# A change to a kernel

A Trainium2 kernel in Tile for eight cores. Each change is traced through the code before it is run; then its result is given, and at the end why.

## The inputs

From the reference program:

~~~python
D_MODEL = 1024
BATCH = 1
SEQ = 1024
DEPTH = 2
GRID_W = 64
NUM_MIXERS = 2
HEAD_DIM = 64
MIX_WIDTH = D_MODEL
A_HEADS = MIX_WIDTH // HEAD_DIM
A_WIN_ROWS = 8
A_WIN_COLS = 16
B_Q_HEADS = MIX_WIDTH // HEAD_DIM
B_KV_HEADS = 4
B_QBLK = 128
ROPE_THETA = 10000.0
ROPE_SECTION = HEAD_DIM // 2
PLE_DIM = 256
NORM_EPS = 1e-6
kernel_name = "hybrid_natten_gqa_axial_rope_encoder"
_drawn_inputs = setup_float32
def setup_float32(seed: int = 0) -> dict:
    key = jax.random.key(0)
    ks = jax.random.split(key, 16)
    n_a = (DEPTH + NUM_MIXERS - 1) // NUM_MIXERS
    n_b = DEPTH // NUM_MIXERS
    kv_w = B_KV_HEADS * HEAD_DIM
    b_in_w = 2 * MIX_WIDTH + 2 * kv_w
    nrm = lambda k, shape, fan: jax.random.normal(k, shape, jnp.float32) * (fan ** -0.5)
    gain = lambda k, shape: 1.0 + 0.05 * jax.random.normal(k, shape, jnp.float32)
    return {
        "x": jax.random.normal(ks[0], (BATCH, SEQ, D_MODEL), jnp.float32),
        "p": jax.random.normal(ks[1], (DEPTH, BATCH, SEQ, PLE_DIM), jnp.float32),
        "norm_g": gain(ks[2], (DEPTH, D_MODEL)),
        "a_w_in": nrm(ks[3], (n_a, D_MODEL, 4 * MIX_WIDTH), D_MODEL),
        "a_rpb": 0.1 * jax.random.normal(ks[4], (n_a, A_HEADS, 2 * A_WIN_ROWS - 1, 2 * A_WIN_COLS - 1), jnp.float32),
        "a_w_out": nrm(ks[5], (n_a, MIX_WIDTH, D_MODEL), MIX_WIDTH),
        "b_w_in": nrm(ks[6], (n_b, D_MODEL, b_in_w), D_MODEL),
        "b_q_norm": gain(ks[7], (n_b, HEAD_DIM)),
        "b_k_norm": gain(ks[8], (n_b, HEAD_DIM)),
        "b_w_out": nrm(ks[9], (n_b, MIX_WIDTH, D_MODEL), MIX_WIDTH),
        "ple_norm_g": gain(ks[10], (DEPTH, D_MODEL)),
        "ple_w_gate": nrm(ks[11], (DEPTH, D_MODEL, D_MODEL), D_MODEL),
        "ple_w_proj": nrm(ks[12], (DEPTH, PLE_DIM, D_MODEL), PLE_DIM),
        "final_norm_g": gain(ks[13], (D_MODEL,)),
    }
def setup_float32(seed=0):
    import zlib
    import numpy as np
    out = dict(_drawn_inputs(seed))
    spreads = {}
    factors = {'norm_g': 7.064, 'a_rpb': 8.0, 'b_q_norm': 8.0, 'b_k_norm': 8.0, 'ple_norm_g': 122.44}
    for name, (base, spread) in spreads.items():
        noise = np.random.default_rng([zlib.crc32(name.encode()), seed]).standard_normal(out[name].shape)
        drawn = base * np.exp(spread * noise) if base else spread * noise
        out[name] = __import__('jax').numpy.asarray(drawn.astype(out[name].dtype))
    for name, factor in factors.items():
        out[name] = (out[name] * factor).astype(out[name].dtype)
    return out
def setup_inputs():
    return {k: jnp.asarray(v).astype(jnp.bfloat16) for k, v in setup_float32(0).items()}
~~~

## The kernel

This version passes the check below. Parts that the changes do not touch are left out, as marked.

~~~python
import numpy as np
import ml_dtypes
from concourse import mybir, bass
from concourse.libnrt import logical_to_physical_core_id, get_dma_mask_from_physical, CoreAddress
F32 = mybir.dt.float32
F32R = mybir.dt.float32r
F16 = mybir.dt.float16
BF16 = mybir.dt.bfloat16
ALU = mybir.AluOpType
ACT = mybir.ActivationFunctionType
AX = mybir.AxisListType
EPS = 1e-6
G8 = [list(range(8))]
NEG = 30000.0
def input_shard_spec():
    return {}
def to_rank0(arm):
    me = logical_to_physical_core_id(arm.logical, arm.node_id_4)
    ph = logical_to_physical_core_id(arm.logical - arm.logical % 8, arm.node_id_4)
    ca = CoreAddress.from_physical(ph)
    return ca.pnc, ca.rid, get_dma_mask_from_physical(me, ph)
def host_tables():
# ... lines 23 to 36 left out
    flip = np.kron(np.eye(2), np.eye(64)[::-1])
    consts = np.concatenate([eye, flip, cm, (cm - 1.0) * NEG], 1).astype(ml_dtypes.bfloat16)
    return rope, consts
def kernel(tc, ins, outs):
    nc = tc.nc
    out = outs[0]
    x = ins["x"][0]
    rope_np, consts_np = host_tables()
    rope_d = nc.inline_tensor(rope_np)
    consts_d = nc.inline_tensor(consts_np)
    rpb_pad = nc.dram_tensor("rpb_pad", [1088], BF16)
    pid = nc.sync.partition_id()
    own = bass.ds(pid * 128, 128)
    def pool(name, **kw):
        c = tc.sbuf_pool(name=name, bufs=1, **kw)
        return c, c.__enter__()
    wpc, wp = pool("wts")
    def ppool(name):
        c = tc.psum_pool(name=name, bufs=1)
        return c, c.__enter__()
    def bank(pl, tag, bufs, dt=F32, nb=1):
        return pl.tile([128, nb * 2048 // (4 if dt in (F32, F32R) else 2)], dt, name="pt_" + tag, tag=tag, bufs=bufs)
    def half(n):
        return slice(n * 512, (n + 1) * 512)
    cst = wp.tile([128, 384], BF16, name="cst")
    nc.scalar.dma_start(out=cst[:], in_=consts_d[:, :])
    idb, flip, cm01, cmneg = cst[:, 0:128], cst[:, 128:256], cst[:, 256:320], cst[:, 320:384]
    idh = wp.tile([128, 128], F16, name="idh")
    mhalf = wp.tile([128, 16], F32, name="mhalf")
    nc.gpsimd.memset(mhalf[:], -0.5)
    kTa = wp.tile([128, 8, 4, 128], F16, name="kTa")
    qTa = wp.tile([128, 16, 128], F16, name="qTa")
    Mz = wp.tile([128, 16, 66], BF16, name="Mz")
    Vl = wp.tile([128, 4, 65], F16, name="Vl")
    one2 = float(np.array([1.0, 1.0], np.float16).view(np.float32)[0])
    f32v = lambda a: a.bitcast(F32)
    nc.gpsimd.memset(f32v(kTa[64:128].rearrange("p a b c -> p (a b c)")), 0.0)
    nc.gpsimd.memset(f32v(kTa[64:65].rearrange("p a b c -> p (a b c)")), one2)
    nc.gpsimd.memset(f32v(qTa[64:128].rearrange("p a b -> p (a b)")), 0.0)
    nc.gpsimd.memset(f32v(Mz[:].rearrange("p a b -> p (a b)")), 0.0)
    nc.gpsimd.memset(Vl[:, :, 64:65], 1.0)
    aqc, aq = pool("aq", side="right")
    qT = aq.tile([128, 2, 1024], F32R, name="qT")
    nc.gpsimd.memset(qT[64:128, 0].bitcast(F32), 0.0)
    nc.gpsimd.memset(qT[0:64, 1].bitcast(F32), 0.0)
    kT = aq.tile([128, 1024], F32R, name="kT")
    V = aq.tile([128, 8, 2, 65], F16, name="V")
    nc.gpsimd.memset(V[:, :, :, 64:65], 1.0)
    G = aq.tile([128, 8, 128], F32, name="G")
    Bt = aq.tile([128, 2, 24 * 64], BF16, name="Bt")
    ogT = aq.tile([128, 8, 128], F16, name="ogT")
    rstd = wp.tile([128, 8], F32, name="rstd")
    hrstd = wp.tile([128, 8], F32, name="hrstd")
    ogr = wp.tile([128, 8, 128], F16, name="ogr")
    pac, pa = pool("pa")
    p1c, p1 = ppool("psA")
    x_sb = pa.tile([128, 8, 1024], BF16, name="x_sb")
    wb = pa.tile([128, 8, 4, 128], BF16, name="wb")
    wr = pa.tile([128, 8, 4, 128], F32R, name="wr")
    hT = pa.tile([128, 8, 1024], F32R, name="hT")
    def ld_x(t, e):
        e.dma_start(out=x_sb[:, t, :], in_=x[t * 128:(t + 1) * 128, :])
    def ld_w(s):
        nc.sync.dma_start(out=wb[:, :, s, :], in_=ins["a_w_in"][0].rearrange("(k p) n -> p k n", p=128)[:, :, bass.ds(pid * 128 + s * 1024, 128)])
    gts = wp.tile([128, 4, 8], BF16, name="gts")
    def ld_g(i, g_):
        nc.scalar.dma_start(out=gts[:, i, :], in_=g_.rearrange("(k p) -> p k", p=128), allow_slow_non_contiguous=True)
    ld_x(0, nc.sync)
    ld_x(1, nc.sync)
    ld_x(2, nc.scalar)
    ld_x(3, nc.scalar)
    ld_g(0, ins["norm_g"][0])
    ld_w(0)
    ld_w(1)
    for t in range(4, 8):
        ld_x(t, nc.sync)
    ld_w(2)
    ld_w(3)
    gA = wp.tile([128, 8], F32, name="gA")
    nc.gpsimd.tensor_copy(gA[:], gts[:, 0, :])
    nc.gpsimd.tensor_copy(idh[:], idb)
    flat = ins["a_rpb"][0].rearrange("h a b -> h (a b)")
    nc.sync.dma_start(out=rpb_pad[64:64 + 930].rearrange("(h c) -> h c", h=2), in_=flat[bass.ds(pid * 2, 2), :])
    nc.sync.dma_start(out=rpb_pad[0:64], in_=flat[0, 0:64])
    nc.sync.dma_start(out=rpb_pad[994:1088], in_=flat[0, 0:94])
    xo = wp.tile([128, 1024], BF16, name="xo")
    nc.sync.dma_start(out=xo[:], in_=x[own, :])
    Ur = pa.tile([128, 2, 14, 64], BF16, name="Ur")
    for h in range(2):
        for qr in range(2):
            base = 64 + 465 * h + (-6 - qr + 7) * 31 + 15 - 63
            nc.sync.dma_start(out=Ur[qr * 64:qr * 64 + 64, h], in_=bass.AP(rpb_pad, base, [[1, 64], [31, 14], [1, 64]]))
    wout = wp.tile([128, 8, 1024], BF16, name="wout", tag="wo")
    wpj, po, wg = [], [], []
    def load_ple(i):
        wpj.append(wp.tile([128, 2, 1024], BF16, name="wpj%d" % i))
        po.append(wp.tile([128, 256], BF16, name="po%d" % i))
        nc.sync.dma_start(out=wpj[i][:], in_=ins["ple_w_proj"][i].rearrange("(k p) n -> p k n", p=128))
        nc.sync.dma_start(out=po[i][:], in_=ins["p"][i, 0][own, :])
    def load_wg(i, tag):
        wg.append(wp.tile([128, 8, 1024], BF16, name="wg%d" % i, tag=tag))
        nc.sync.dma_start(out=wg[i][:], in_=ins["ple_w_gate"][i].rearrange("(k p) n -> p k n", p=128))
    load_ple(0)
    nc.sync.dma_start(out=wout[:], in_=ins["a_w_out"][0].rearrange("(k p) n -> p k n", p=128))
    for i, g_ in enumerate([ins["ple_norm_g"][0], ins["norm_g"][1], ins["ple_norm_g"][1]]):
        nc.sync.dma_start(out=gts[:, i + 1, :], in_=g_.rearrange("(k p) -> p k", p=128), allow_slow_non_contiguous=True)
    load_wg(0, "wg")
    tab = wp.tile([128, 128], F32, name="tab")
    nc.sync.dma_start(out=tab[:], in_=rope_d[own, :])
    qkg = wp.tile([128, 2, 64], BF16, name="qkg")
    nc.sync.dma_start(out=qkg[:, 0], in_=ins["b_q_norm"][0].partition_broadcast(128))
    nc.sync.dma_start(out=qkg[:, 1], in_=ins["b_k_norm"][0].partition_broadcast(128))
    gfin = wp.tile([128, 1024], BF16, name="gfin")
    nc.sync.dma_start(out=gfin[:], in_=ins["final_norm_g"][:].partition_broadcast(128))
    msc = tc.manual_schedule(engines={mybir.EngineType.PE, mybir.EngineType.Activation, mybir.EngineType.DVE})
    msc.__enter__()
    ss = pa.tile([128, 8], F32, name="ss")
    def x_tile(t):
        for kh in range(2):
            pt = bank(p1, "tp", 2, BF16)
            for j in range(4):
                nc.tensor.transpose(pt[:, j * 128:(j + 1) * 128], x_sb[:, t, (kh * 4 + j) * 128:(kh * 4 + j + 1) * 128], idb)
            dst = hT[:, kh * 4:kh * 4 + 4, t * 128:(t + 1) * 128]
            src = pt[:, 0:512].rearrange("p (a b) -> p a b", b=128)
            if kh == 0:
                nc.vector.tensor_copy(dst, src)
            else:
                nc.scalar.copy(dst, src)
    def ssq_tile(t):
        junk = pa.tile([128, 1024], BF16, name="junk", tag="junk%d" % (t % 2), bufs=1)
        if t % 2 == 0:
            nc.scalar.activation(out=junk[:], in_=x_sb[:, t, :], func=ACT.Square, accum_out=ss[:, t:t + 1])
        else:
            nc.vector.tensor_tensor_reduce(out=junk[:], in0=x_sb[:, t, :], in1=x_sb[:, t, :], scale=1.0, scalar=0.0,
                                           op0=ALU.mult, op1=ALU.add, accum_out=ss[:, t:t + 1])
    def wscale(k, s0, e):
        if e == 0:
            nc.vector.tensor_scalar(wr[:, k, s0:s0 + 2, :], wb[:, k, s0:s0 + 2, :], gA[:, k:k + 1], None, op0=ALU.mult)
        elif e == 1:
            nc.scalar.activation(out=wr[:, k, s0:s0 + 2, :], in_=wb[:, k, s0:s0 + 2, :], func=ACT.Copy, scale=gA[:, k:k + 1])
        else:
            nc.gpsimd.tensor_scalar(wr[:, k, s0:s0 + 2, :], wb[:, k, s0:s0 + 2, :], gA[:, k:k + 1], None, op0=ALU.mult)
    Rbc = pa.tile([128, 1024], F32, name="Rbc")
    pqk = {}
    def proj_qk(s, n):
        pq = bank(p1, "pq", 4)
        for k in range(8):
            nc.tensor.matmul(pq[:], lhsT=wr[:, k, s, :], rhs=hT[:, k, half(n)], start=(k == 0), stop=(k == 7))
        pqk[s, n] = pq
    idr = wp.tile([128, 128], F32R, name="idr")
    nc.gpsimd.tensor_copy(idr[:], idb)
    rhl = wp.tile([128, 2, 8], F32R, name="rhl")
    def rbc(n):
        rb = bank(p1, "tp", 2)
        for t in range(4):
            for u in range(2):
                nc.tensor.matmul(rb[:, t * 128:(t + 1) * 128], lhsT=rhl[:, u, n * 4 + t:n * 4 + t + 1].broadcast_to([128, 128]), rhs=idr[:], start=(u == 0), stop=(u == 1))
        nc.scalar.copy(Rbc[:, half(n)], rb[:])
    def evac_qk(s, n):
        for h in range(2 - s):
            r = slice(64 * h, 64 * h + 64) if s == 0 else slice(0, 128)
            dst = qT[r, h, half(n)] if s == 0 else kT[:, half(n)]
            nc.vector.scalar_tensor_tensor(out=dst, in0=pqk[s, n][r], scalar=(0.125, 1.0)[s], in1=Rbc[r, half(n)], op0=ALU.mult, op1=ALU.mult)
    def bias_tile(h):
        ur = Ur[:, h].rearrange("p a b -> p (a b)")
        be = Bt[:, h, 0:896].rearrange("p (a b) -> p a b", b=64)
        for n in range(2):
            up = bank(p1, "tp", 2)
            nc.tensor.matmul(up[:, 0:448], lhsT=flip, rhs=ur[:, n * 448:(n + 1) * 448], start=True, stop=True)
            nc.vector.tensor_tensor(out=be[:, n * 7:n * 7 + 7], in0=up[:, 0:448].rearrange("p (a b) -> p a b", b=64),
                                    in1=cm01.unsqueeze(1).broadcast_to([128, 7, 64]), op=ALU.mult)
        nc.gpsimd.tensor_tensor(out=be, in0=be, in1=cmneg.unsqueeze(1).broadcast_to([128, 14, 64]), op=ALU.add)
        nc.gpsimd.tensor_copy(Bt[:, h, 896:1536], Bt[:, h, 128:768])
        nc.gpsimd.memset(Bt[0:64, h, 896 + 512:1536], -NEG)
        nc.gpsimd.memset(Bt[64:128, h, 896:896 + 64], -NEG)
        nc.gpsimd.memset(Bt[64:128, h, 1536 - 64:1536], -NEG)
    pvs = {}
    def vg_mm(t):
        pv = pvs[t] = bank(p1, "sm" if t % 4 < 2 else "tp", 2)
        for k in range(8):
            nc.tensor.matmul(pv[:, 0:256], lhsT=hT[:, k, t * 128:(t + 1) * 128], rhs=wr[:, k, 2:4, :].rearrange("p a b -> p (a b)"), start=(k == 0), stop=(k == 7))
    def vg_ev(t):
        pv = pvs[t]
        nc.vector.tensor_scalar(V[:, t, :, 0:64], pv[:, 0:128].rearrange("p (h d) -> p h d", d=64), rstd[:, t:t + 1], None, op0=ALU.mult)
        th = aq.tile([128, 128], F32, name="th", tag="th", bufs=8)
        gs = aq.tile([128, 128], F32, name="gs", tag="gs", bufs=8)
        nc.scalar.activation(out=th[:], in_=pv[:, 128:256], func=ACT.Tanh, scale=hrstd[:, t:t + 1])
        nc.scalar.activation(out=gs[:], in_=pv[:, 128:256], func=ACT.Copy, scale=hrstd[:, t:t + 1])
        nc.gpsimd.tensor_tensor(out=th[:], in0=th[:], in1=gs[:], op=ALU.mult)
        nc.gpsimd.tensor_tensor(out=G[:, t, :], in0=th[:], in1=gs[:], op=ALU.add)
    def ple_pre(i, al):
        tp = al(BF16)
        pT = wp.tile([128, 2, 128], BF16, name="pT%d" % i)
        for k in range(2):
            nc.tensor.transpose(tp[:, k * 128:(k + 1) * 128], po[i][:, k * 128:(k + 1) * 128], idb)
        nc.scalar.copy(pT[:].rearrange("p a b -> p (a b)"), tp[:, 0:256])
        hp = wp.tile([128, 1024], F32, name="hp%d" % i, tag="hp")
        for n in range(2):
            pp = al(F32)
            for k in range(2):
                nc.tensor.matmul(pp[:], lhsT=pT[:, k, :], rhs=wpj[i][:, k, half(n)], start=(k == 0), stop=(k == 1))
            nc.scalar.mul(hp[:, half(n)], pp[:], 0.5)
        return hp
    def warm(n):
        wm = bank(p1, "sm", 2)
        for _ in range(n):
            nc.tensor.matmul(wm[:, 0:384], lhsT=idb, rhs=cst[:], start=True, stop=True)
    warm(6)
    for t in range(4):
        x_tile(t)
        if t < 3:
            warm(2)
    for k in range(4):
        wscale(k, 0, 0)
        wscale(k + 4, 0, 1)
    ssq_tile(0)
    ssq_tile(1)
    proj_qk(0, 0)
    x_tile(4)
    x_tile(5)
    ssq_tile(2)
    ssq_tile(3)
    proj_qk(1, 0)
    x_tile(6)
    x_tile(7)
    for k in range(8):
        wscale(k, 2, 2 if k < 4 else (k % 2))
    for t in range(4, 8):
        ssq_tile(t)
    tmp = wp.tile([128, 8], F32, name="rtmp")
    nc.gpsimd.tensor_scalar(tmp[:], ss[:], 1.0 / 1024, EPS, op0=ALU.mult, op1=ALU.add)
    nc.gpsimd.tensor_tensor(out=rstd[:], in0=tmp[:], in1=mhalf[:, 0:8], op=ALU.pow)
    nc.gpsimd.tensor_scalar(hrstd[:], rstd[:], 0.5, None, op0=ALU.mult)
    proj_qk(0, 1)
    proj_qk(1, 1)
    bias_tile(0)
    vg_mm(0)
    bias_tile(1)
    vg_mm(1)
    nc.vector.tensor_copy(rhl[:, 0], rstd[:])
    nc.vector.tensor_tensor(out=rhl[:, 1], in0=rstd[:], in1=rhl[:, 0], op=ALU.subtract)
    rbc(0)
    rbc(1)
    vg_ev(0)
    vg_ev(1)
    hp0 = None
    for t in range(2, 8):
        vg_mm(t)
        vg_ev(t)
        if t < 6:
            evac_qk((t - 2) % 2, (t - 2) // 2)
        if t == 5:
            hp0 = ple_pre(0, lambda dt: bank(p1, "pq", 4, dt))
    p1c.__exit__(None, None, None)
    pac.__exit__(None, None, None)
    bwc, bw = pool("bw")
    win = bw.tile([128, 8, 2560], BF16, name="win")
    Va = bw.tile([128, 8, 4, 65], F16, name="Va")
    wsrc = ins["b_w_in"][0].rearrange("(k p) n -> p k n", p=128)
    load_ple(1)
    for c0, c1 in ((1024, 1536), (0, 1024), (1536, 2560)):
        nc.sync.dma_start(out=win[:, :, c0:c1], in_=wsrc[:, :, c0:c1])
    wbo = wp.tile([128, 8, 1024], BF16, name="wbo")
    nc.sync.dma_start(out=wbo[:], in_=ins["b_w_out"][0].rearrange("(k p) n -> p k n", p=128))
    load_wg(1, "wo")
    aac, aa = pool("aa", side="right")
    p2c_, pA = ppool("psB")
    def geom(b):
        if b < 2:
            return 0, 512
        if b >= 6:
            return 512, 512
        return (2 * b - 4) * 64, 640
    U = {}
    Sring = pA.tile([128, 2048], F32, name="Sring")
    Sring = pA.tile([128, 2048], F32, name="Sring")
    for b in range(8):
        U[b] = dict(rs=aa.tile([128, 2], F32, name="rs%d" % b), mx=aa.tile([128, 2], F32, name="mx%d" % b), PT={}, P={}, S={})
    def a_S(b, h):
        ks, nk = geom(b)
        base = ((2 * b + h) % 3) * 640
        cut = {0: 512, 640: 384, 1280: 256}[base]
        S = U[b]["S"][h] = Sring[:, base:base + 640]
        for o, n in ((0, cut), (cut, nk - cut)):
            if n:
                nc.tensor.matmul(S[:, o:o + n], lhsT=qT[:, h, b * 128:(b + 1) * 128], rhs=kT[:, ks + o:ks + o + n], start=True, stop=True)
    def a_soft(b, h):
        ks, nk = geom(b)
        u = U[b]
        if nk == 512:
            off = (ks // 64 - 2 * b + 6) * 64
            bias = Bt[:, h, off:off + 512]
        else:
            bias = Bt[:, h, 896:1536]
        Sn = aa.tile([128, 640], F32, name="Sn", tag="Sn", bufs=3)
        nc.vector.tensor_tensor_reduce(out=Sn[:, 0:nk], in0=u["S"][h][:, 0:nk], in1=bias, scale=-1.0, scalar=3.0e38,
                                       op0=ALU.add, op1=ALU.min, accum_out=u["mx"][:, h:h + 1])
        P = aa.tile([128, 640], F16, name="P", tag="P", bufs=4)
        nc.scalar.activation(out=P[:, 0:nk], in_=Sn[:, 0:nk], func=ACT.Exp, scale=-1.0, bias=u["mx"][:, h:h + 1])
        u["P"][h] = P
    def a_T(b, h):
        ks, nk = geom(b)
        u = U[b]
        ptp = bank(pA, "ptp", 3, F16)
        for c in range(nk // 128):
            nc.tensor.transpose(ptp[:, c * 128:(c + 1) * 128], u["P"][h][:, c * 128:(c + 1) * 128], idh[:])
        PT = aa.tile([128, 640], F16, name="PT", tag="PT", bufs=3)
        if h == 0:
            nc.vector.tensor_copy(PT[:, 0:nk], ptp[:, 0:nk])
        else:
            nc.scalar.copy(PT[:, 0:nk], ptp[:, 0:nk])
        u["PT"][h] = PT
    pob = bank(pA, "po", 1)
    potb = pob[:].bitcast(F16)
    def a_AV(b, h):
        ks, nk = geom(b)
        u = U[b]
        nch = nk // 128
        base = (b % 2) * 132
        for c in range(nch):
            nc.tensor.matmul(pob[:, base + h * 65:base + (h + 1) * 65], lhsT=u["PT"][h][:, c * 128:(c + 1) * 128], rhs=V[:, ks // 128 + c, h, :],
                             start=(c == 0), stop=(c == nch - 1))
    def a_rs(b):
        u = U[b]
        pv = u["pv"] = pob[:, (b % 2) * 132:(b % 2) * 132 + 130].rearrange("p (h d) -> p h d", d=65)
        nc.vector.reciprocal(u["rs"][:].unsqueeze(2), pv[:, :, 64:65])
        rG = u["rG"] = aa.tile([128, 2, 64], F32, name="rG", tag="rG", bufs=3)
        nc.gpsimd.tensor_tensor(out=rG[:], in0=G[:, b, :].rearrange("p (h d) -> p h d", d=64), in1=u["rs"][:].unsqueeze(2).broadcast_to([128, 2, 64]), op=ALU.mult)
    def a_og(b):
        u = U[b]
        og = u["og"] = aa.tile([128, 128], F16, name="og", tag="og", bufs=3)
        nc.vector.tensor_tensor(out=og[:].rearrange("p (h d) -> p h d", d=64), in0=u["pv"][:, :, 0:64], in1=u["rG"][:], op=ALU.mult)
    def a_ogT(b):
        og = U[b]["og"]
        tb = 544 + (b % 2) * 128
        nc.tensor.transpose(potb[:, tb:tb + 128], og[:], idh[:])
        nc.scalar.copy(ogT[:, b, :], potb[:, tb:tb + 128])
    a_S(0, 0)
    a_S(0, 1)
    for i in range(23):
        if i + 2 < 16:
            a_S((i + 2) // 2, i % 2)
        if i < 16:
            a_soft(i // 2, i % 2)
        if 0 <= i - 2 < 16:
            a_T((i - 2) // 2, i % 2)
        if 0 <= i - 3 < 16:
            a_AV((i - 3) // 2, (i - 3) % 2)
        if i >= 5 and i % 2 == 1 and (i - 5) // 2 < 8:
            a_rs((i - 5) // 2)
        if i >= 6 and i % 2 == 0 and (i - 6) // 2 < 8:
            a_og((i - 6) // 2)
        if i >= 7 and i % 2 == 1 and (i - 7) // 2 < 8:
            a_ogT((i - 7) // 2)
    with tc.collective(replica_groups=G8, shared_outs=[ogr[:]], sems=1) as cc:
        n = cc.remote_dma_broadcast_einops(ogr[:], ogT[:], remote_sem=cc.sems[0], rearrange="R p S f -> S p R f")
        cc.wait_inc(cc.sems[0], n, acquire=[ogr[:]])
    p2c_.__exit__(None, None, None)
    aac.__exit__(None, None, None)
    aqc.__exit__(None, None, None)
    p2c, p2 = pool("p2", side="right")
    p3c, p3 = ppool("psC")
    def pS():
        return bank(p3, "S", 2, nb=2)
    def pst(dt=F32):
        return bank(p3, "st", 3, dt)
    CG, SG = [], []
    for i, sc in ((0, 0.125), (1, 1.0)):
        cg = wp.tile([128, 64], F32, name="cg%d" % i)
        sg = wp.tile([128, 2, 2, 16], F32, name="sg%d" % i)
# ... lines 407 to 411 left out
        if sc != 1.0:
            nc.gpsimd.tensor_scalar(cg[:], cg[:], sc, None, op0=ALU.mult)
            nc.gpsimd.tensor_scalar(sg[:], sg[:], sc, None, op0=ALU.mult)
        CG.append(cg)
        SG.append(sg)
    xh0 = p2.tile([128, 1024], F32, name="xh0", tag="xh")
    nc.gpsimd.tensor_tensor(out=xh0[:], in0=xo[:], in1=hp0[:], op=ALU.add)
    def gain_T(src, gi, dst, k0, nk):
        tp = pst(F16)
        for j in range(nk):
            nc.tensor.transpose(tp[:, j * 128:(j + 1) * 128], src[:, (k0 + j) * 128:(k0 + j + 1) * 128], idh[:])
        nc.vector.tensor_tensor(out=dst[:, k0:k0 + nk, :], in0=tp[:, 0:nk * 128].rearrange("p (a b) -> p a b", b=128),
                                in1=gts[:, gi, k0:k0 + nk].unsqueeze(2).broadcast_to([128, nk, 128]), op=ALU.mult)
    def acc(py, lT, w, c0, ks):
        for k in ks:
            nc.tensor.matmul(py, lhsT=lT[:, k, :], rhs=w[:, k, c0:c0 + 512], start=(k == 0), stop=(k == 7))
    def sq_acc(src, s2, j, sl):
        jk = p2.tile([128, 512], BF16, name="jk", tag="jk", bufs=1)
        nc.scalar.activation(out=jk[:, 0:sl.stop - sl.start], in_=src[:, sl], func=ACT.Square, accum_out=s2[:, j:j + 1])
    def mean_eps(s2, nm, n):
        s1 = p2.tile([128, 4], F32, name=nm + "s1")
        a_ = s1[:, 0:1]
        nc.gpsimd.tensor_tensor(out=a_, in0=s2[:, 0:1], in1=s2[:, 1:2], op=ALU.add)
        for j in range(2, n):
            nc.gpsimd.tensor_tensor(out=a_, in0=a_, in1=s2[:, j:j + 1], op=ALU.add)
        nc.gpsimd.tensor_scalar(a_, a_, 1.0 / 1024, EPS, op0=ALU.mult, op1=ALU.add)
        return a_
    def rsq(src, nm, mulby=None):
        r = p2.tile([128, 1], F32, name=nm + "r")
        nc.gpsimd.tensor_tensor(out=r[:], in0=src, in1=mhalf[:, 0:1], op=ALU.pow)
        if mulby is not None:
            nc.gpsimd.tensor_scalar(r[:], r[:], mulby, None, op0=ALU.mult)
        return r
    PIECES = ((0, 512), (512, 256), (768, 256))
    def out_and_ple(i, lT, w, xres, hp, xh, nm, fin):
        x1h = p2.tile([128, 1024], F16, name="x1h", tag="xh16", bufs=2)
        xp = p2.tile([128, 1024], F32, name="xp", tag="xp")
        hTp = p2.tile([128, 8, 128], F16, name="hTp", tag="hT16", bufs=2)
        s2 = p2.tile([128, 2], F32, name=nm + "s2")
        py, pg = pS(), pS()
# ... lines 452 to 467 left out
        for j, (c0, cw) in enumerate(PIECES):
            sl = slice(c0, c0 + cw)
            t_ = p2.tile([128, 512], F32, name="t_ple", tag="t_ple", bufs=3)
# ... lines 471 to 473 left out
    x2h = p2.tile([128, 1024], F16, name="x2h", tag="xh16", bufs=2)
    x2 = p2.tile([128, 1024], F32, name="x2")
    hT2 = p2.tile([128, 8, 128], F16, name="hT2", tag="hT16", bufs=2)
    s2b = p2.tile([128, 4], F32, name="s2b")
    pkv = bank(p3, "o", 1)
    pq = [None]
    def fin0(j, sl, u, xp):
        nc.vector.tensor_tensor(out=x2h[:, sl], in0=u, in1=xp[:, sl], op=ALU.add)
        nc.gpsimd.tensor_tensor(out=x2[:, sl], in0=u, in1=xp[:, sl], op=ALU.add)
        sq_acc(x2h, s2b, j, sl)
        k0, nk = sl.start // 128, (sl.stop - sl.start) // 128
        gain_T(x2h, 2, hT2, k0, nk)
        acc(pkv[:], hT2, win, 1024, range(k0, k0 + nk))
        if j == 0:
            pq[0] = pS()
            acc(pq[0][:, half(0)], hT2, win, 0, range(4))
    out_and_ple(0, ogr, wout, xo, hp0, xh0, "pl0", fin0)
    pq = pq[0]
    acc(pq[:, half(0)], hT2, win, 0, range(4, 8))
    me2 = mean_eps(s2b, "b", 3)
    epsr = p2.tile([128, 1], F32, name="epsr")
    nc.gpsimd.tensor_scalar(epsr[:], me2, EPS, None, op0=ALU.mult)
    r2 = rsq(me2, "b")
    hr2 = p2.tile([128, 1], F32, name="hr2")
    nc.gpsimd.tensor_scalar(hr2[:], r2[:], 0.5, None, op0=ALU.mult)
    v3 = lambda a: a.rearrange("p (h d) -> p h d", d=64)
    def nr_stats(src, nh):
        w = nh * 64
        sq = p2.tile([128, 512], F32, name="sq", tag="sq", bufs=2)
        nc.scalar.activation(out=sq[:, 0:w], in_=src, func=ACT.Square)
        ssq = p2.tile([128, 8], F32, name="ssq", tag="ssq", bufs=2)
        nc.vector.reduce_sum(out=ssq[:, 0:nh], in_=v3(sq[:, 0:w]), axis=AX.X)
        rr = p2.tile([128, 8], F32, name="rr", tag="rr", bufs=3)
        tmp = p2.tile([128, 8], F32, name="rrt", tag="rrt", bufs=2)
        nc.gpsimd.tensor_scalar(tmp[:, 0:nh], ssq[:, 0:nh], 1.0 / 64, epsr[:], op0=ALU.mult, op1=ALU.add)
        nc.gpsimd.tensor_tensor(out=rr[:, 0:nh], in0=tmp[:, 0:nh], in1=mhalf[:, 0:nh], op=ALU.pow)
        return rr
    def rope(src, xs, eng, nh, i):
        w = nh * 64
        t1 = p2.tile([128, 512], F32, name="t1", tag="t1", bufs=2)
        t2 = p2.tile([128, 512], F32, name="t2", tag="t2", bufs=2)
        nc.vector.tensor_tensor(out=v3(t1[:, 0:w]), in0=v3(src), in1=CG[i][:].unsqueeze(1).broadcast_to([128, nh, 64]), op=ALU.mult)
        xv = xs.rearrange("p (h s u f) -> p h s u f", s=2, u=2, f=16)
        tv = t2[:, 0:w].rearrange("p (h s u f) -> p h s u f", s=2, u=2, f=16)
        for u in range(2):
            eng.tensor_tensor(out=tv[:, :, :, u], in0=xv[:, :, :, 1 - u], in1=SG[i][:, :, u].unsqueeze(1).broadcast_to([128, nh, 2, 16]), op=ALU.mult)
        nc.vector.tensor_tensor(out=t1[:, 0:w], in0=t1[:, 0:w], in1=t2[:, 0:w], op=ALU.add)
        return t1
    ql = p2.tile([128, 1024], F16, name="ql")
    GB = p2.tile([128, 1024], F32, name="GB")
    kTl = p2.tile([64, 4, 128], F16, name="kTl")
    kl = p2.tile([128, 256], F16, name="kl")
    def q_T(n):
        tq = pst(F16)
        for h in range(8):
            hh = n * 8 + h
            nc.tensor.transpose(tq[0:64, h * 128:(h + 1) * 128], ql[:, hh * 64:(hh + 1) * 64], idh[:])
        nc.vector.tensor_copy(qTa[0:64, n * 8:(n + 1) * 8].rearrange("p a b -> p (a b)"), tq[0:64, :])
    def scale_heads(dst, t1, rr, nh):
        nc.vector.tensor_tensor(out=v3(dst), in0=v3(t1), in1=rr[:, 0:nh].unsqueeze(2).broadcast_to([128, nh, 64]), op=ALU.mult)
    rrk = nr_stats(pkv[:, 0:256], 4)
# ... lines 535 to 544 left out
    with tc.collective(replica_groups=G8, shared_outs=[kTa[0:64], Va[:]], sems=2) as cc:
        n1 = cc.remote_dma_broadcast_einops(Va[:], Vl[:], remote_sem=cc.sems[0], repeat="R p h f -> S p R h f")
        n2 = cc.remote_dma_broadcast_einops(kTa[0:64], kTl[:], remote_sem=cc.sems[1], repeat="R p h f -> S p R h f")
        cc.wait_inc(cc.sems[0], n1, acquire=[Va[:]])
        cc.wait_inc(cc.sems[1], n2, acquire=[kTa[0:64]])
    t10 = rope(pq[:, half(0)], pq[:, half(0)], nc.vector, 8, 0)
# ... lines 551 to 555 left out
    xs = p2.tile([128, 512], F32, name="xs")
# ... lines 557 to 559 left out
    t_ = p2.tile([128, 1024], F32, name="tg", tag="xp")
    gs_ = p2.tile([128, 1024], F32, name="gs_", tag="xh")
# ... lines 562 to 567 left out
    ogb = p2.tile([128, 1024], F16, name="ogb", tag="xh16", bufs=2)
    def p1_head(h):
        kv = h // 4
        S = pS()
        for n in range(2):
            nc.tensor.matmul(S[:, half(n)], lhsT=qTa[:, h, :], rhs=kTa[:, 4 * n:4 * n + 4, kv, :], start=True, stop=True)
        nc.vector.reduce_max(out=Mz[:, h, 64:65], in_=S[:], axis=AX.X, negate=True)
    def p1_row(kv):
        mr = pst()
        for j in range(4):
            nc.tensor.matmul(mr[0:65, j * 128:(j + 1) * 128], lhsT=Mz[:, 4 * kv + j, 0:65], rhs=idb, start=True, stop=True)
        nc.scalar.copy(qTa[64:65, 4 * kv:4 * kv + 4, :].rearrange("p a b -> p (a b)"), mr[64:65, :])
    def st_exp(kv, c):
        st = pst()
        nc.tensor.matmul(st[:], lhsT=kTa[:, c, kv, :], rhs=qTa[:, 4 * kv:4 * kv + 4, :].rearrange("p a b -> p (a b)"), start=True, stop=True)
        pt = p2.tile([128, 512], F16, name="ptB", tag="ptB", bufs=4)
        nc.scalar.activation(out=pt[:], in_=st[:], func=ACT.Exp)
        return pt
    def av(kv, c, pt, o):
        for j in range(4):
            nc.tensor.matmul(o[:, j * 65:(j + 1) * 65], lhsT=pt[:, j * 128:(j + 1) * 128], rhs=Va[:, c, kv, :], start=(c == 0 and j == 0), stop=(c == 7), skip_group_check=True)
    def fin(kv, o):
        ov = o[:, 0:260].rearrange("p (h d) -> p h d", d=65)
        rc = p2.tile([128, 4], F32, name="rc", tag="rc", bufs=2)
        nc.vector.reciprocal(rc[:].unsqueeze(2), ov[:, :, 64:65])
        on = p2.tile([128, 256], F32, name="on", tag="on", bufs=2)
        nc.vector.tensor_tensor(out=v3(on[:]), in0=ov[:, :, 0:64], in1=rc[:].unsqueeze(2).broadcast_to([128, 4, 64]), op=ALU.mult)
        sl = slice(kv * 256, (kv + 1) * 256)
        e = nc.vector if kv == 3 else nc.gpsimd
        e.tensor_tensor(out=ogb[:, sl], in0=on[:], in1=GB[:, sl], op=ALU.mult)
    ogTb = p2.tile([128, 8, 128], F16, name="ogTb", tag="hT16", bufs=2)
    def ogb_T(kv):
        tp = pst(F16)
        for j in range(2):
            nc.tensor.transpose(tp[:, j * 128:(j + 1) * 128], ogb[:, (kv * 2 + j) * 128:(kv * 2 + j + 1) * 128], idh[:])
        nc.vector.tensor_copy(ogTb[:, kv * 2:kv * 2 + 2, :].rearrange("p a b -> p (a b)"), tp[:, 0:256])
# ... lines 604 to 608 left out
    for kv in range(4):
# ... lines 610 to 628 left out
        if kv == 2:
            hp1 = ple_pre(1, lambda dt: pst(dt))
            xh1 = p2.tile([128, 1024], F32, name="xh1", tag="xh")
            nc.gpsimd.tensor_tensor(out=xh1[:], in0=x2[:], in1=hp1[:], op=ALU.add)
    ogb_T(3)
    x4 = p2.tile([128, 1024], F32, name="x4", tag="x4")
    x4g = p2.tile([128, 1024], F32, name="x4g", tag="xs4g")
    s2f = p2.tile([128, 4], F32, name="s2f")
    def fin1(j, sl, u, xp):
        nc.vector.tensor_tensor(out=x4[:, sl], in0=u, in1=xp[:, sl], op=ALU.add)
        sq_acc(x4, s2f, j, sl)
        if j < 2:
            nc.gpsimd.tensor_tensor(out=x4g[:, sl], in0=x4[:, sl], in1=gfin[:, sl], op=ALU.mult)
        else:
            nc.vector.tensor_tensor(out=x4g[:, sl], in0=x4[:, sl], in1=gfin[:, sl], op=ALU.mult)
    out_and_ple(1, ogTb, wbo, x2, hp1, xh1, "pl1", fin1)
    rf = rsq(mean_eps(s2f, "fin", 3), "fin")
    yo = wp.tile([128, 2, 512], BF16, name="yo")
# ... lines 647 to 653 left out
    yall = fp.tile([128, 2, 8, 512], BF16, name="yall")
# ... lines 655 to 670 left out
~~~

## The check

Each version is built for the chip and then run in the instruction-level simulator with its race detector on. The run must end, and the outputs must be finite and agree with the reference within bounds. A version can fail by a data race, a semaphore race, a deadlock, NaN or inf, wrong values, a read of memory that it has not written, or a refusal by the build. The simulator fills memory that was never written with NaN and refuses most reads of bytes that still belong to an earlier tile. Tile gives a tile its slot at its first write; tiles of one tag take their slots in the order in which the code first writes them, while other ready work may be reordered; a deadlock over slots is found when the kernel is built.

## Change 1, to the kernel above

~~~diff
--- before.py
+++ after.py
@@ -83,11 +83,15 @@
     V = aq.tile([128, 8, 2, 65], F16, name="V")
     nc.gpsimd.memset(V[:, :, :, 64:65], 1.0)
     G = aq.tile([128, 8, 128], F32, name="G")
-    Bt = aq.tile([128, 2, 24 * 64], BF16, name="Bt")
+    Bt = aq.tile([128, 2, 23 * 64], BF16, name="Bt")
     ogT = aq.tile([128, 8, 128], F16, name="ogT")
     rstd = wp.tile([128, 8], F32, name="rstd")
     hrstd = wp.tile([128, 8], F32, name="hrstd")
     ogr = wp.tile([128, 8, 128], F16, name="ogr")
+    aac, aa = pool("aa", side="right")
+    Pz = [aa.tile([128, 640], F16, name="P%d" % i) for i in range(4)]
+    for p_ in Pz:
+        nc.gpsimd.memset(p_[:, 576:640], 0.0)
     pac, pa = pool("pa")
     p1c, p1 = ppool("psA")
     x_sb = pa.tile([128, 8, 1024], BF16, name="x_sb")
@@ -110,22 +114,22 @@
     ld_w(1)
     for t in range(4, 8):
         ld_x(t, nc.sync)
-    ld_w(2)
-    ld_w(3)
-    gA = wp.tile([128, 8], F32, name="gA")
-    nc.gpsimd.tensor_copy(gA[:], gts[:, 0, :])
-    nc.gpsimd.tensor_copy(idh[:], idb)
     flat = ins["a_rpb"][0].rearrange("h a b -> h (a b)")
     nc.sync.dma_start(out=rpb_pad[64:64 + 930].rearrange("(h c) -> h c", h=2), in_=flat[bass.ds(pid * 2, 2), :])
     nc.sync.dma_start(out=rpb_pad[0:64], in_=flat[0, 0:64])
     nc.sync.dma_start(out=rpb_pad[994:1088], in_=flat[0, 0:94])
-    xo = wp.tile([128, 1024], BF16, name="xo")
-    nc.sync.dma_start(out=xo[:], in_=x[own, :])
-    Ur = pa.tile([128, 2, 14, 64], BF16, name="Ur")
+    ld_w(2)
+    ld_w(3)
+    Ur = pa.tile([128, 2, 480], BF16, name="Ur")
     for h in range(2):
         for qr in range(2):
             base = 64 + 465 * h + (-6 - qr + 7) * 31 + 15 - 63
-            nc.sync.dma_start(out=Ur[qr * 64:qr * 64 + 64, h], in_=bass.AP(rpb_pad, base, [[1, 64], [31, 14], [1, 64]]))
+            nc.sync.dma_start(out=Ur[qr * 64:qr * 64 + 64, h, 0:468], in_=bass.AP(rpb_pad, base, [[1, 64], [1, 468]]))
+    xo = wp.tile([128, 1024], BF16, name="xo")
+    nc.sync.dma_start(out=xo[:], in_=x[own, :])
+    gA = wp.tile([128, 8], F32, name="gA")
+    nc.gpsimd.tensor_copy(gA[:], gts[:, 0, :])
+    nc.gpsimd.tensor_copy(idh[:], idb)
     wout = wp.tile([128, 8, 1024], BF16, name="wout", tag="wo")
     wpj, po, wg = [], [], []
     def load_ple(i):
@@ -151,9 +155,13 @@
     msc = tc.manual_schedule(engines={mybir.EngineType.PE, mybir.EngineType.Activation, mybir.EngineType.DVE})
     msc.__enter__()
     ss = pa.tile([128, 8], F32, name="ss")
+    turn = [0]
+    def b4(dt=F32):
+        turn[0] += 1
+        return bank(p1, ("tp", "po")[turn[0] % 2], 2, dt)
     def x_tile(t):
         for kh in range(2):
-            pt = bank(p1, "tp", 2, BF16)
+            pt = b4(BF16)
             for j in range(4):
                 nc.tensor.transpose(pt[:, j * 128:(j + 1) * 128], x_sb[:, t, (kh * 4 + j) * 128:(kh * 4 + j + 1) * 128], idb)
             dst = hT[:, kh * 4:kh * 4 + 4, t * 128:(t + 1) * 128]
@@ -179,15 +187,23 @@
     Rbc = pa.tile([128, 1024], F32, name="Rbc")
     pqk = {}
     def proj_qk(s, n):
-        pq = bank(p1, "pq", 4)
+        if s == 0:
+            pqk[n] = bank(p1, "S", 2, nb=2)
         for k in range(8):
-            nc.tensor.matmul(pq[:], lhsT=wr[:, k, s, :], rhs=hT[:, k, half(n)], start=(k == 0), stop=(k == 7))
-        pqk[s, n] = pq
+            nc.tensor.matmul(pqk[n][:, half(s)], lhsT=wr[:, k, s, :], rhs=hT[:, k, half(n)], start=(k == 0), stop=(k == 7))
     idr = wp.tile([128, 128], F32R, name="idr")
     nc.gpsimd.tensor_copy(idr[:], idb)
     rhl = wp.tile([128, 2, 8], F32R, name="rhl")
+    tmp = wp.tile([128, 8], F32, name="rtmp")
+    def rstd_half(n):
+        q = slice(4 * n, 4 * n + 4)
+        nc.gpsimd.tensor_scalar(tmp[:, q], ss[:, q], 1.0 / 1024, EPS, op0=ALU.mult, op1=ALU.add)
+        nc.gpsimd.tensor_tensor(out=rstd[:, q], in0=tmp[:, q], in1=mhalf[:, 0:4], op=ALU.pow)
+        nc.gpsimd.tensor_copy(rhl[:, 0, q], rstd[:, q])
+        nc.gpsimd.tensor_tensor(out=rhl[:, 1, q], in0=rstd[:, q], in1=rhl[:, 0, q], op=ALU.subtract)
+        nc.gpsimd.tensor_scalar(hrstd[:, q], rstd[:, q], 0.5, None, op0=ALU.mult)
     def rbc(n):
-        rb = bank(p1, "tp", 2)
+        rb = b4()
         for t in range(4):
             for u in range(2):
                 nc.tensor.matmul(rb[:, t * 128:(t + 1) * 128], lhsT=rhl[:, u, n * 4 + t:n * 4 + t + 1].broadcast_to([128, 128]), rhs=idr[:], start=(u == 0), stop=(u == 1))
@@ -196,30 +212,30 @@
         for h in range(2 - s):
             r = slice(64 * h, 64 * h + 64) if s == 0 else slice(0, 128)
             dst = qT[r, h, half(n)] if s == 0 else kT[:, half(n)]
-            nc.vector.scalar_tensor_tensor(out=dst, in0=pqk[s, n][r], scalar=(0.125, 1.0)[s], in1=Rbc[r, half(n)], op0=ALU.mult, op1=ALU.mult)
+            nc.vector.scalar_tensor_tensor(out=dst, in0=pqk[n][r, half(s)], scalar=(0.125, 1.0)[s], in1=Rbc[r, half(n)], op0=ALU.mult, op1=ALU.mult)
     def bias_tile(h):
-        ur = Ur[:, h].rearrange("p a b -> p (a b)")
         be = Bt[:, h, 0:896].rearrange("p (a b) -> p a b", b=64)
         for n in range(2):
-            up = bank(p1, "tp", 2)
-            nc.tensor.matmul(up[:, 0:448], lhsT=flip, rhs=ur[:, n * 448:(n + 1) * 448], start=True, stop=True)
+            up = b4()
+            u0 = Ur[:, h, n * 217:n * 217 + 64]
+            ur = bass.AP(u0.tensor, u0.offset, [u0.ap[0], [31, 7], [1, 64]])
+            nc.tensor.matmul(up[:, 0:448], lhsT=flip, rhs=ur, start=True, stop=True)
             nc.vector.tensor_tensor(out=be[:, n * 7:n * 7 + 7], in0=up[:, 0:448].rearrange("p (a b) -> p a b", b=64),
                                     in1=cm01.unsqueeze(1).broadcast_to([128, 7, 64]), op=ALU.mult)
         nc.gpsimd.tensor_tensor(out=be, in0=be, in1=cmneg.unsqueeze(1).broadcast_to([128, 14, 64]), op=ALU.add)
-        nc.gpsimd.tensor_copy(Bt[:, h, 896:1536], Bt[:, h, 128:768])
-        nc.gpsimd.memset(Bt[0:64, h, 896 + 512:1536], -NEG)
+        nc.gpsimd.tensor_copy(Bt[:, h, 896:1472], Bt[:, h, 128:704])
+        nc.gpsimd.memset(Bt[0:64, h, 896 + 512:1472], -NEG)
         nc.gpsimd.memset(Bt[64:128, h, 896:896 + 64], -NEG)
-        nc.gpsimd.memset(Bt[64:128, h, 1536 - 64:1536], -NEG)
     pvs = {}
     def vg_mm(t):
-        pv = pvs[t] = bank(p1, "sm" if t % 4 < 2 else "tp", 2)
+        pv = pvs[t] = b4()
         for k in range(8):
             nc.tensor.matmul(pv[:, 0:256], lhsT=hT[:, k, t * 128:(t + 1) * 128], rhs=wr[:, k, 2:4, :].rearrange("p a b -> p (a b)"), start=(k == 0), stop=(k == 7))
     def vg_ev(t):
         pv = pvs[t]
         nc.vector.tensor_scalar(V[:, t, :, 0:64], pv[:, 0:128].rearrange("p (h d) -> p h d", d=64), rstd[:, t:t + 1], None, op0=ALU.mult)
-        th = aq.tile([128, 128], F32, name="th", tag="th", bufs=8)
-        gs = aq.tile([128, 128], F32, name="gs", tag="gs", bufs=8)
+        th = aq.tile([128, 128], F32, name="th", tag="th", bufs=4)
+        gs = aq.tile([128, 128], F32, name="gs", tag="gs", bufs=4)
         nc.scalar.activation(out=th[:], in_=pv[:, 128:256], func=ACT.Tanh, scale=hrstd[:, t:t + 1])
         nc.scalar.activation(out=gs[:], in_=pv[:, 128:256], func=ACT.Copy, scale=hrstd[:, t:t + 1])
         nc.gpsimd.tensor_tensor(out=th[:], in0=th[:], in1=gs[:], op=ALU.mult)
@@ -237,87 +253,63 @@
                 nc.tensor.matmul(pp[:], lhsT=pT[:, k, :], rhs=wpj[i][:, k, half(n)], start=(k == 0), stop=(k == 1))
             nc.scalar.mul(hp[:, half(n)], pp[:], 0.5)
         return hp
-    def warm(n):
-        wm = bank(p1, "sm", 2)
+    wmt = [None]
+    def warm(n, al=None):
+        wm = (al or b4)()
         for _ in range(n):
             nc.tensor.matmul(wm[:, 0:384], lhsT=idb, rhs=cst[:], start=True, stop=True)
-    warm(6)
-    for t in range(4):
-        x_tile(t)
-        if t < 3:
-            warm(2)
-    for k in range(4):
-        wscale(k, 0, 0)
-        wscale(k + 4, 0, 1)
     ssq_tile(0)
     ssq_tile(1)
+    x_tile(0)
+    x_tile(1)
+    x_tile(2)
+    x_tile(3)
+    warm(2)
+    for k in range(8):
+        wscale(k, 0, (0, 1, 0, 2, 0, 1, 0, 2)[k])
+    ssq_tile(2)
+    ssq_tile(3)
+    rstd_half(0)
     proj_qk(0, 0)
     x_tile(4)
+    proj_qk(1, 0)
     x_tile(5)
-    ssq_tile(2)
-    ssq_tile(3)
-    proj_qk(1, 0)
+    ssq_tile(4)
+    ssq_tile(5)
     x_tile(6)
     x_tile(7)
+    ssq_tile(6)
+    ssq_tile(7)
+    rstd_half(1)
+    rbc(0)
     for k in range(8):
-        wscale(k, 2, 2 if k < 4 else (k % 2))
-    for t in range(4, 8):
-        ssq_tile(t)
-    tmp = wp.tile([128, 8], F32, name="rtmp")
-    nc.gpsimd.tensor_scalar(tmp[:], ss[:], 1.0 / 1024, EPS, op0=ALU.mult, op1=ALU.add)
-    nc.gpsimd.tensor_tensor(out=rstd[:], in0=tmp[:], in1=mhalf[:, 0:8], op=ALU.pow)
-    nc.gpsimd.tensor_scalar(hrstd[:], rstd[:], 0.5, None, op0=ALU.mult)
+        wscale(k, 2, (0, 2, 1, 2, 0, 2, 1, 2)[k])
+    evac_qk(0, 0)
+    evac_qk(1, 0)
     proj_qk(0, 1)
     proj_qk(1, 1)
     bias_tile(0)
+    bias_tile(1)
+    rbc(1)
     vg_mm(0)
-    bias_tile(1)
+    evac_qk(0, 1)
+    evac_qk(1, 1)
     vg_mm(1)
-    nc.vector.tensor_copy(rhl[:, 0], rstd[:])
-    nc.vector.tensor_tensor(out=rhl[:, 1], in0=rstd[:], in1=rhl[:, 0], op=ALU.subtract)
-    rbc(0)
-    rbc(1)
     vg_ev(0)
     vg_ev(1)
-    hp0 = None
-    for t in range(2, 8):
-        vg_mm(t)
-        vg_ev(t)
-        if t < 6:
-            evac_qk((t - 2) % 2, (t - 2) // 2)
-        if t == 5:
-            hp0 = ple_pre(0, lambda dt: bank(p1, "pq", 4, dt))
-    p1c.__exit__(None, None, None)
-    pac.__exit__(None, None, None)
-    bwc, bw = pool("bw")
-    win = bw.tile([128, 8, 2560], BF16, name="win")
-    Va = bw.tile([128, 8, 4, 65], F16, name="Va")
-    wsrc = ins["b_w_in"][0].rearrange("(k p) n -> p k n", p=128)
-    load_ple(1)
-    for c0, c1 in ((1024, 1536), (0, 1024), (1536, 2560)):
-        nc.sync.dma_start(out=win[:, :, c0:c1], in_=wsrc[:, :, c0:c1])
-    wbo = wp.tile([128, 8, 1024], BF16, name="wbo")
-    nc.sync.dma_start(out=wbo[:], in_=ins["b_w_out"][0].rearrange("(k p) n -> p k n", p=128))
-    load_wg(1, "wo")
-    aac, aa = pool("aa", side="right")
-    p2c_, pA = ppool("psB")
     def geom(b):
         if b < 2:
             return 0, 512
         if b >= 6:
             return 512, 512
-        return (2 * b - 4) * 64, 640
+        return (2 * b - 4) * 64, 576
     U = {}
-    Sring = pA.tile([128, 2048], F32, name="Sring")
-    Sring = pA.tile([128, 2048], F32, name="Sring")
     for b in range(8):
         U[b] = dict(rs=aa.tile([128, 2], F32, name="rs%d" % b), mx=aa.tile([128, 2], F32, name="mx%d" % b), PT={}, P={}, S={})
     def a_S(b, h):
         ks, nk = geom(b)
-        base = ((2 * b + h) % 3) * 640
-        cut = {0: 512, 640: 384, 1280: 256}[base]
-        S = U[b]["S"][h] = Sring[:, base:base + 640]
-        for o, n in ((0, cut), (cut, nk - cut)):
+        S = U[b]["S"][h] = bank(p1, "S", 2, nb=2)
+        for o, n in ((0, 512), (512, nk - 512)):
             if n:
                 nc.tensor.matmul(S[:, o:o + n], lhsT=qT[:, h, b * 128:(b + 1) * 128], rhs=kT[:, ks + o:ks + o + n], start=True, stop=True)
     def a_soft(b, h):
@@ -327,52 +319,63 @@
             off = (ks // 64 - 2 * b + 6) * 64
             bias = Bt[:, h, off:off + 512]
         else:
-            bias = Bt[:, h, 896:1536]
+            bias = Bt[:, h, 896:1472]
         Sn = aa.tile([128, 640], F32, name="Sn", tag="Sn", bufs=3)
         nc.vector.tensor_tensor_reduce(out=Sn[:, 0:nk], in0=u["S"][h][:, 0:nk], in1=bias, scale=-1.0, scalar=3.0e38,
                                        op0=ALU.add, op1=ALU.min, accum_out=u["mx"][:, h:h + 1])
-        P = aa.tile([128, 640], F16, name="P", tag="P", bufs=4)
+        P = Pz[(2 * b + h) % 4]
         nc.scalar.activation(out=P[:, 0:nk], in_=Sn[:, 0:nk], func=ACT.Exp, scale=-1.0, bias=u["mx"][:, h:h + 1])
         u["P"][h] = P
     def a_T(b, h):
         ks, nk = geom(b)
         u = U[b]
-        ptp = bank(pA, "ptp", 3, F16)
-        for c in range(nk // 128):
+        w = (nk + 127) // 128 * 128
+        ptp = bank(p1, "tp", 2, F16)
+        for c in range(w // 128):
             nc.tensor.transpose(ptp[:, c * 128:(c + 1) * 128], u["P"][h][:, c * 128:(c + 1) * 128], idh[:])
         PT = aa.tile([128, 640], F16, name="PT", tag="PT", bufs=3)
         if h == 0:
-            nc.vector.tensor_copy(PT[:, 0:nk], ptp[:, 0:nk])
+            nc.vector.tensor_copy(PT[:, 0:w], ptp[:, 0:w])
         else:
-            nc.scalar.copy(PT[:, 0:nk], ptp[:, 0:nk])
+            nc.scalar.copy(PT[:, 0:w], ptp[:, 0:w])
         u["PT"][h] = PT
-    pob = bank(pA, "po", 1)
-    potb = pob[:].bitcast(F16)
     def a_AV(b, h):
         ks, nk = geom(b)
         u = U[b]
-        nch = nk // 128
-        base = (b % 2) * 132
+        nch = (nk + 127) // 128
+        if h == 0:
+            u["po"] = bank(p1, "po", 2)
         for c in range(nch):
-            nc.tensor.matmul(pob[:, base + h * 65:base + (h + 1) * 65], lhsT=u["PT"][h][:, c * 128:(c + 1) * 128], rhs=V[:, ks // 128 + c, h, :],
+            nc.tensor.matmul(u["po"][:, h * 65:(h + 1) * 65], lhsT=u["PT"][h][:, c * 128:(c + 1) * 128], rhs=V[:, ks // 128 + c, h, :],
                              start=(c == 0), stop=(c == nch - 1))
     def a_rs(b):
         u = U[b]
-        pv = u["pv"] = pob[:, (b % 2) * 132:(b % 2) * 132 + 130].rearrange("p (h d) -> p h d", d=65)
+        pv = u["pv"] = u["po"][:, 0:130].rearrange("p (h d) -> p h d", d=65)
         nc.vector.reciprocal(u["rs"][:].unsqueeze(2), pv[:, :, 64:65])
-        rG = u["rG"] = aa.tile([128, 2, 64], F32, name="rG", tag="rG", bufs=3)
-        nc.gpsimd.tensor_tensor(out=rG[:], in0=G[:, b, :].rearrange("p (h d) -> p h d", d=64), in1=u["rs"][:].unsqueeze(2).broadcast_to([128, 2, 64]), op=ALU.mult)
+        if b < 6:
+            rG = u["rG"] = aa.tile([128, 2, 64], F32, name="rG", tag="rG", bufs=3)
+            nc.gpsimd.tensor_tensor(out=rG[:], in0=G[:, b, :].rearrange("p (h d) -> p h d", d=64), in1=u["rs"][:].unsqueeze(2).broadcast_to([128, 2, 64]), op=ALU.mult)
+        else:
+            a_og(b)
     def a_og(b):
         u = U[b]
+        if "og" in u:
+            return
         og = u["og"] = aa.tile([128, 128], F16, name="og", tag="og", bufs=3)
-        nc.vector.tensor_tensor(out=og[:].rearrange("p (h d) -> p h d", d=64), in0=u["pv"][:, :, 0:64], in1=u["rG"][:], op=ALU.mult)
+        if b < 6:
+            nc.vector.tensor_tensor(out=og[:].rearrange("p (h d) -> p h d", d=64), in0=u["pv"][:, :, 0:64], in1=u["rG"][:], op=ALU.mult)
+        else:
+            for h in range(2):
+                nc.vector.scalar_tensor_tensor(out=og[:, h * 64:h * 64 + 64], in0=u["pv"][:, h, 0:64], scalar=u["rs"][:, h:h + 1],
+                                               in1=G[:, b, h * 64:h * 64 + 64], op0=ALU.mult, op1=ALU.mult)
     def a_ogT(b):
-        og = U[b]["og"]
-        tb = 544 + (b % 2) * 128
-        nc.tensor.transpose(potb[:, tb:tb + 128], og[:], idh[:])
-        nc.scalar.copy(ogT[:, b, :], potb[:, tb:tb + 128])
+        u = U[b]
+        t_ = u["po"][:].bitcast(F16)[:, 544:672]
+        nc.tensor.transpose(t_, u["og"][:], idh[:])
+        nc.scalar.copy(ogT[:, b, :], t_)
     a_S(0, 0)
     a_S(0, 1)
+    hp0 = None
     for i in range(23):
         if i + 2 < 16:
             a_S((i + 2) // 2, i % 2)
@@ -380,18 +383,40 @@
             a_soft(i // 2, i % 2)
         if 0 <= i - 2 < 16:
             a_T((i - 2) // 2, i % 2)
+        if i >= 7 and i % 2 == 1 and (i - 7) // 2 < 8:
+            a_ogT((i - 7) // 2)
         if 0 <= i - 3 < 16:
             a_AV((i - 3) // 2, (i - 3) % 2)
         if i >= 5 and i % 2 == 1 and (i - 5) // 2 < 8:
             a_rs((i - 5) // 2)
         if i >= 6 and i % 2 == 0 and (i - 6) // 2 < 8:
             a_og((i - 6) // 2)
-        if i >= 7 and i % 2 == 1 and (i - 7) // 2 < 8:
-            a_ogT((i - 7) // 2)
+        if i < 3:
+            for t in (2 + 2 * i, 3 + 2 * i):
+                vg_mm(t)
+                vg_ev(t)
+        if i == 2:
+            pac.__exit__(None, None, None)
+            bwc, bw = pool("bw")
+            win = bw.tile([128, 8, 2560], BF16, name="win")
+            Va = bw.tile([128, 8, 4, 65], F16, name="Va")
+            wsrc = ins["b_w_in"][0].rearrange("(k p) n -> p k n", p=128)
+            load_ple(1)
+            for c0, c1 in ((1024, 1536), (0, 1024), (1536, 2560)):
+                nc.sync.dma_start(out=win[:, :, c0:c1], in_=wsrc[:, :, c0:c1])
+            wbo = bw.tile([128, 8, 1024], BF16, name="wbo")
+            nc.sync.dma_start(out=wbo[:], in_=ins["b_w_out"][0].rearrange("(k p) n -> p k n", p=128))
+            load_wg(1, "wo")
+        if i == 17:
+            hp0 = ple_pre(0, lambda dt: bank(p1, "S", 2, dt, nb=2)[:, 0:512 if dt == F32 else 1024])
+        if i >= 18:
+            wm = bank(p1, "S", 2, nb=2)
+            for _ in range(4):
+                nc.tensor.matmul(wm[:, 0:384], lhsT=idb, rhs=cst[:], start=True, stop=True)
     with tc.collective(replica_groups=G8, shared_outs=[ogr[:]], sems=1) as cc:
         n = cc.remote_dma_broadcast_einops(ogr[:], ogT[:], remote_sem=cc.sems[0], rearrange="R p S f -> S p R f")
         cc.wait_inc(cc.sems[0], n, acquire=[ogr[:]])
-    p2c_.__exit__(None, None, None)
+    p1c.__exit__(None, None, None)
     aac.__exit__(None, None, None)
     aqc.__exit__(None, None, None)
     p2c, p2 = pool("p2", side="right")
~~~

### Trace

1. The hunks in order.
   - `Bt` shrinks to 23*64. Pool `aa` opens early on the right, with four fixed tiles `Pz`, columns 576:640 zeroed.
   - Loads are reordered. `Ur` becomes [128, 2, 480], filled by 468-element runs.
   - `b4` alternates PSUM tags "tp" and "po". `proj_qk` uses a two-bank "S" tile. `rstd_half` runs on GpSimd.
   - `evac_qk` follows. `bias_tile` reads `Ur` with a [31, 7], [1, 64] pattern and builds a 576 bias. `vg_mm` uses `b4`; "th"/"gs" get 4 slots.
   - The prologue is reordered. psB is dropped and `geom` gives 576.
   - `a_S`, `a_T` and `a_AV` take tiles of p1; `a_rs`/`a_og` branch at b = 6; `a_ogT` moves ahead of `a_AV`.
   - vg 2..7, the close of `pa`, the opening of `bw` with `wbo`, `ple_pre` and warm matmuls move into the loop.

2. PSUM space: "tp" 2 banks, "po" 2 banks, "S" 2 × 2 banks, together 8, the whole of a partition. psC opens after `p1c.__exit__`. This closes.

3. SBUF: does the early `aa` fit beside `pa`?
   - `pa`: 16384 + 8192 + 16384 + 32768 + 1920 + 32 + 4096 + 4096 = 83872, against 85536 before.
   - `aq`: 8192 + 4096 + 2080 + 4096 + 5888 + 2048 + 2048 + 2048 = 30496, against 34848 before.
   - `aa`: 5120 + 512 + 7680 + 3840 + 1536 + 768 = 19456, new in this phase.
   - `wp` loses `wbo`, 16384.
   - Net: 19456 − 1664 − 4352 − 16384 = −2944 bytes. The peak of this phase is lower than in the passing kernel, whatever the unseen `wp` tiles are.
   - `bw` is 40960 + 4160 + 16384 = 61504, inside the room `pa` left; later, `wp` plus `bw` is unchanged. The close of `bw` is not printed, so whether `wbo` outlives its use cannot be read; `Va`, in the same pool, is needed through the kv loop.

4. Pool order: left is wp, pa, then bw; right is aq, aa, then p2. At i == 2 `pa` is on top of the left side. Its last users, `vg_mm(6)` and `vg_mm(7)` on `hT` and `wr`, are emitted just before. `Rbc`, `Ur`, `x_sb` and `junk` were finished earlier. This closes.

5. `Ur` indices. Old element (p, r, c) was pad[base + p + 31r + c]; new element m is pad[base + p + m]. With n = 1 the pattern starts at 217 = 7*31 and its last element is 217 + 186 + 63 = 466, below 468. The unwritten 468:480 is never read. The largest DRAM index is base 512 (h = 1, qr = 0) + 63 + 467 = 1042, below 1088; the smallest base is 16. All 1088 elements are written by the three loads. The partition entry comes from `u0.ap[0]` and the later steps stay inside the row, as the Trainium skill's SBUF page requires of an operand. The bf16 starts are even bytes. This closes.

6. Window width. For b = 2..5 the query rows 2b and 2b+1 span key rows 2b−4 to 2b+4: nine rows, 576 keys. The bias copy 128:704 lands in 896:1472 with width 576. The first query row masks 1408:1472 and the second masks 896:960. The removed memset covered the tenth row, now gone. The 512 cases read offsets 384, 256, 128 and 0, all ending by 896.

7. Do the transposes read unwritten P columns? For nk = 576, w = 640; columns 0:576 come from Exp and 576:640 from the memset. No Exp reaches past 576, so the zeros last. For nk = 512, w = 512, so stale 512:576 is not read. `a_AV` at b = 5 uses V chunks 3 to 7; the second half of chunk 7 is multiplied by zero and is finite. All of V is emitted by i = 2, before the first `a_AV` at i = 3. Reuse of `Pz[j]` at i follows the transposes of i − 4, emitted at i − 2.

8. "S" slots: `a_S(1,0)` at i = 0 is the third score tile on two slots, and is written ahead of `a_soft(0,0)`, its slot's reader. Is that a cycle?
   - PE stalls until DVE finishes the reduce of S(0,0). On DVE that reduce is preceded by `vg_ev(0)` and `vg_ev(1)`, whose matmuls are earlier on PE. It proceeds, the slot frees, PE goes on.
   - At i = 1, `a_S(1,1)` waits for `a_soft(0,1)`. DVE does `vg_ev(2)` and `vg_ev(3)` first, needing `vg_mm(2)` and `vg_mm(3)`, which PE issued before.
   - At middle i = 8, `a_S(5,0)` needs the reduce of i = 8; DVE work ahead of it needs PE work of i = 7 only. The last, i = 13, is alike.
   - `pqk[0]` and `pqk[1]` are evacuated before `a_S(0,0)`. No cycle.

9. "tp"/"po" slots. Turns 1–8 serve tiles x 0–3, 9 warm, 10–17 x 4–7, 18 rbc, 19–22 bias, 23 rbc, 24–25 vg 0–1, 26–31 vg 2–7, with a_T(0,0) before turn 30. Each tile's predecessor two back on its tag has its reader earlier in code, for instance vg 4 needs vg 0, read by `vg_ev(0)`. At i = 7 `a_ogT(0)` is emitted before `a_AV(2,0)` takes the third `po` tile; the move makes this order hold. No cycle.

10. Accumulation bits. The h = 0 group in `u["po"]` finishes at i = 2b+3 before the h = 1 start clears the bank at 2b+4, and data stay. The transpose goes to f16 544:672, fp32 columns 272:336, clear of 0:130, after `og` was computed from the bank. The PSUM page of the Trainium skill says a start clears bits and not data, so the h = 0 sums survive.

11. `rstd_half(0)` reads ss 0:4 after `ssq_tile` 0–3, and half 1 after 4–7; `rbc(0)`, `rbc(1)` and `vg_ev` follow. All operands are SBUF, legal for GpSimd, and `rhl` is written as F32R. `evac_qk` reads bank halves that proj wrote: s = 0 in 0:512, s = 1 in 512:1024.

12. For b ≥ 6, `scalar_tensor_tensor` takes one PSUM tensor, `rs` as [128, 1], and G from SBUF; all start at partition 0. The second `a_og` call returns. `ple_pre` at i = 17 takes three "S" tiles after the last `a_soft`; its slices are one bank wide. Warm tiles are written and never read. The product (pv·rs)·G equals the old pv·(G·rs) up to rounding.

13. Forecast: no fault found. The riskiest new access is the transpose of P columns 576:640, closed by `nc.gpsimd.memset(p_[:, 576:640], 0.0)` and by nk never exceeding 576; the third score tile on two slots closes because `a_soft` sits on another engine. The remaining doubt is the unprinted close of `bw` and the hand-built `Ur` pattern.

Verdict before the run: it passes the check (chance of passing: 82 in 100).

### Result

The version passed the check.

## Why change 1 passed

A near version deadlocked:

~~~text
concourse.bass_interp.DeadlockException: Deadlock detected!
Tile wg1_611 (needed by I-612, InstDMACopy from kernel.py::142) is waiting for a slot of tag 'wo' of pool 'wts' (bufs=1); all of that tag's slots are held by wout_178.
Tile pt_po_703 (needed by I-704, InstMatmult from kernel.py::349) is waiting for a slot of tag 'po' of pool 'psA' (bufs=2); all of that tag's slots are held by pt_po_626, pt_po_661.
If the tiles on a line above must be live at the same time, raise bufs= for their tag or give some of them another tag.
Core 0, ins I-705, InstMatmult from kernel.py::349 deadlocked waiting for instruction I-704, InstMatmult from kernel.py::349 to start in instruction I-705
[cut]
~~~

From that version to this one:

~~~diff
--- before.py
+++ after.py
@@ -384,4 +384,6 @@
         if 0 <= i - 2 < 16:
             a_T((i - 2) // 2, i % 2)
+        if i >= 7 and i % 2 == 1 and (i - 7) // 2 < 8:
+            a_ogT((i - 7) // 2)
         if 0 <= i - 3 < 16:
             a_AV((i - 3) // 2, (i - 3) % 2)
@@ -390,6 +392,4 @@
         if i >= 6 and i % 2 == 0 and (i - 6) // 2 < 8:
             a_og((i - 6) // 2)
-        if i >= 7 and i % 2 == 1 and (i - 7) // 2 < 8:
-            a_ogT((i - 7) // 2)
         if i < 3:
             for t in (2 + 2 * i, 3 + 2 * i):
~~~

The place where it could most easily have broken is tag "po" of p1, whose two slots carry `u["po"]` through the attention loop. A block keeps its tile from `a_AV(b, 0)` at i = 2b+3 until `a_ogT(b)` at i = 2b+7, because that transpose and its copy use the same bank. At i = 7, `a_AV(2, 0)` needs a third tile while blocks 0 and 1 hold both slots.

This version emits `a_ogT((i - 7) // 2)` before `a_AV`. By then `a_og(0)` stands at i = 6, so the transpose and `nc.scalar.copy(ogT[:, b, :], t_)` can finish and free block 0's slot.

The near version differs only in having `a_ogT` at the end of the trip. Its message names `pt_po_703`, needed by matmul I-704, waiting on tag 'po' with `pt_po_626` and `pt_po_661` holding both slots: likely blocks 2, 0 and 1. With PE in written order, the matmul waits for a release that needs a later PE transpose.

The rule, from the check's text and the message: a tile takes its slot at its first write, so on an engine kept in written order no user of the old holder may stand behind that write; here it is the PE transpose, on which the last user, the ScalarE copy, waits. The `wg1_611` line is likely a consequence: `wout` is needed later in both versions.

On a chip. No chip run of this version is shown, and a pass in the simulator leaves that open.

The trace in hindsight. Step 9 decided it: it ran i = 7, placed `a_ogT(0)` ahead of the third attention tile of tag "po", and said that the move makes the order hold, which is what the near version's deadlock confirms. Step 8 slips in one detail: at i = 8 the DVE work of trip 7 ahead of the reduce, `a_soft(3, 1)` and `a_rs(1)`, needs PE work of i = 5 and i = 6, not of i = 7; its conclusion of no cycle stands. The byte sums of step 3, the `Ur` bounds of step 5, the bias offsets of step 6 and the 31 turns of step 9 recount as written. Step 13 ranks the zeroed P columns as the riskiest access, although the slot order of step 9 was the narrower margin. Step 3 left the unprinted close of `bw` open; in this check, the pass settles that, and likewise the hand-built `Ur` pattern named in step 13.

To carry over. When a change puts a long-lived PSUM tile on a tag with few slots in a software-pipelined loop, find the trip where the tile that needs the old tile's slot is first written (with two slots, the third tile) and, if that engine is kept in written order, check that the old tile's last use on that same engine is written earlier.
